# A change to a kernel

A Trainium2 kernel in raw Bass. Each change is traced through the code before it is run; then its result is given, and at the end why.

## The inputs

From the reference program:

~~~python
D_MODEL = 1024
BATCH = 1
SEQ = 512
DEPTH = 2
HEAD_DIM = 64
N_A_LAYERS = DEPTH // 2
N_B_LAYERS = DEPTH - N_A_LAYERS
MAIN_W = (3 * D_MODEL) // 4
DIFF_HEADS = MAIN_W // (2 * HEAD_DIM)
DIFF_W = DIFF_HEADS * 2 * HEAD_DIM
SB_HEADS = MAIN_W // HEAD_DIM
SB_W = SB_HEADS * HEAD_DIM
MEM_HEADS = 4
MEM_LEN = 256
MEM_W = D_MODEL - MAIN_W
MEM_HEAD_DIM = MEM_W // MEM_HEADS
MIX_W = DIFF_W + MEM_W
A_IN = 3 * DIFF_W + MEM_W + MIX_W
B_IN = SB_W + MEM_W + MIX_W
ROPE_DIM = HEAD_DIM // 4
ROPE_THETA = 500000.0
BLOCK = 128
EPS = 1e-6
CHUNK = 64
GM_WIDTH = 1024
GM_GROUPS = 4
GM_BLOCK = 128
MLA_HEADS = 8
MLA_NOPE = 128
MLA_ROPE = 64
MLA_VDIM = 128
MLA_QK_DIM = MLA_NOPE + MLA_ROPE
MLA_Q_RANK = 384
MLA_KV_RANK = 256
MLA_WIDTH = MLA_HEADS * MLA_VDIM
ROPE_THETA_2 = 10000.0
Q_BLOCK = 128
LRU_WIDTH = 1280
LRU_BLOCKS = 16
LRU_BW = LRU_WIDTH // LRU_BLOCKS
LRU_C = 8.0
CONV_W = 4
N_IN = sum(IN_SIZES)
_drawn_inputs = setup_inputs
def setup_inputs(seed=0):
    out = dict(first_inputs(seed))
    for name, value in second_inputs(seed + 1).items():
        if name != "x":
            out[name + "_2"] = value
    return out
def setup_inputs(seed=0):
    import zlib
    import numpy as np
    out = dict(_drawn_inputs(seed))
    spreads = {}
    factors = {'a_q_norm': 4.754,
     'a_k_norm': 4.111,
     'a_lambda_q1': 3.3,
     'a_lambda_k2': 8.0,
     'a_subln': 3.773,
     'kv_norm': 5.679,
     'b_norm': 5.498,
     'mem_norm': 8.0,
     'mem_q_norm': 8.0,
     'mem_k_norm': 8.0,
     'gm_ln_g_2': 40.288,
     'gm_ln_b_2': 42.424,
     'gm_bs_2': 36.8,
     'mla_q_norm_g_2': 23.371,
     'mla_kv_norm_g_2': 22.996,
     'lru_b_a_2': 64.0,
     'lru_b_x_2': 64.0,
     'post_norm_g_2': 23.032,
     'lru_conv_w_2': 4.9,
     'lru_conv_b_2': 8.0,
     'lru_w_a_2': 8.0,
     'lru_w_x_2': 8.0,
     'lru_lambda_2': 8.0,
     'w_proj_c_2': 4.444}
    for name, (base, spread) in spreads.items():
        noise = np.random.default_rng([zlib.crc32(name.encode()), seed]).standard_normal(out[name].shape)
        drawn = base * np.exp(spread * noise) if base else spread * noise
        out[name] = __import__('jax').numpy.asarray(drawn.astype(out[name].dtype))
    for name, factor in factors.items():
        out[name] = (out[name] * factor).astype(out[name].dtype)
    return out
~~~

## The kernel

This version passes the check below. Parts that the changes do not touch are left out, as marked.

~~~python
import math
import numpy as np
import concourse.bass as bass
from concourse import mybir
FP32 = mybir.dt.float32
FP32R = mybir.dt.float32r
INT32 = mybir.dt.int32
BF16 = mybir.dt.bfloat16
ACT = mybir.ActivationFunctionType
ALU = mybir.AluOpType
AX_X = mybir.AxisListType.X
P = 128
SEQ, DM = 512, 1024
KT = DM // P
TB = SEQ // P
HD = 64
MAIN = 768
MT = MAIN // P
# ... lines 19 to 22 left out
LAYERS = 2
LH = 8
QR, KVR = 3, 2
# ... lines 26 to 35 left out
    at, k = 8 * (t // 5), t % 5
# ... lines 37 to 41 left out
LRU = np.array([lru_channel(t, p) for t in range(LT) for p in range(P)])
ACROSS = [(0, 0), (0, 2), (1, 0), (1, 2)]
def names(prefix, n):
    return [f"{prefix}{i}" for i in range(n)]
def first_stream():
    mem = lambda l: names(f"mem{l}.k", 2) + names(f"mem{l}.v", 2)
    out = names("a.q", MT) + names("a.k", MT) + names("a.qm", 2) + names("a.v", 6) + mem(0)
    out += names("a.gate", KT) + names("a.out", KT) + mem(1)
    out += names("b.k", MT) + ["b.v4", "b.v5"] + names("b.v", 4) + names("b.qm", 2) + names("b.q", MT)
    return out + names("b.gate", KT) + names("b.out", KT)
def branch_out(s, blocks):
    out, at = [], 0
    for d in range(KT):
        out.append(f"{s}.merge{d}")
        while at * 8 < blocks * (d + 1):
            out.append(f"{s}.proj{at}")
# ... lines 58 to 64 stand in the diff
        out += [f"u{c}", f"za{c}"]
# ... lines 66 to 71 stand in the diff
def columns(parts):
    at, out = 0, {}
    for name, n in parts:
        out[name] = at
        at += n
# ... lines 77 to 79 left out
LAYER_COLS, N_LAYER = columns([("pre", 8), ("cq", QR), ("ckv", KVR), ("post", 8), ("conv", 4 * LT),
# ... lines 81 to 85 left out
class Signals:
# ... lines 87 to 90 left out
    def sem(self, kind):
        if kind not in self.sems:
            self.sems[kind] = self.nc.alloc_semaphore(f"{self.section}_{kind}")
            self.counts[kind] = 0
        return self.sems[kind]
    def mark(self, kind, *keys):
        sem = self.sem(kind)
        self.counts[kind] += 1
        for key in keys:
            self.plan[key, self.section] = (kind, self.counts[kind])
        return sem, 1
    def after(self, *key):
        if not self.rehearsed:
            return self.sem("rehearsal"), 1
        kind, count = self.rehearsed[key, self.section]
        return self.sem(kind), count
# ... lines 107 to 114 left out
    def mark(self, kind, *keys):
        return self.signals.mark(kind, *[self.named(k) for k in keys])
    def after(self, *key):
        return self.signals.after(*self.named(key))
def build(nc, stream, x_in, mem_in, pos_in, const_in, tables_in, first_in, layer_in, rows_in, ws_in, out, plans):
    base = -(-nc.sbuf_base // 64) * 64
    cursor = [0]
    def place(name, at, shape, dt=FP32):
        size = int(np.prod(shape[1:]))
        assert base + 4 * (at + size) <= nc.sbuf_usable_end, name
        return nc.alloc_sbuf_tensor_at(name, shape, dt, offset=base + 4 * at)
    def sb(name, shape, dt=FP32):
        at = cursor[0]
# ... lines 128 to 133 left out
    at_h = cursor[0]
# ... lines 135 to 138 left out
    at_sq = cursor[0]
# ... lines 140 to 143 left out
    tmp = sb("tmp", [P, SEQ])
# ... lines 145 to 148 left out
    at_raw = cursor[0]
    raw = sb("raw", [P, 2, SEQ])
    nrm = sb("nrm", [P, 2, SEQ])
    rot = sb("rot", [P, 2, SEQ])
    gate = sb("gate", [P, 2, SEQ])
    at_y = cursor[0]
    y = sb("y", [P, LT, 2, SEQ], FP32R)
    at_0 = cursor[0]
    at_1 = at_y + 2 * MT * SEQ + TB * MAIN
    km, vm = place("km", at_1, [P, 2, 2, MEM]), place("vm", at_1 + 1024, [P, 2, 2, MEM])
    qm, yf1 = place("qm", at_1 + 2048, [P, 2, SEQ]), place("yf1", at_1 + 3072, [P, KT, SEQ])
    memraw, mem_inv = place("memraw", at_1 + 7168, [P, KT, MEM]), place("mem_inv", at_1 + 10496, [P, MEM])
    mh = place("mh", at_1 + 3072, [P, KT, 2, MEM], FP32R)
    PT = 1664
    prob1, pt1 = place("prob1", at_raw, [P, 8, SEQ]), place("pt1", at_1 + 7168, [P, 2 * PT])
    pt3 = place("pt3", at_sq, [P, PT])
    q1, k1 = place("q1", at_y, [P, MT, SEQ]), place("k1", at_y + 3072, [P, MT, SEQ])
    v1 = place("v1", at_y + 6144, [P, TB, MAIN])
# ... lines 167 to 174 stand in the diff
    ws, bs = place("ws", at_0 + 8704, [P, 4, P]), place("bs", at_0 + 9216, [P, 4 * P])
    bs_halves, one_row = place("bs_halves", at_raw + 1024, [P, 2, 4 * P], FP32R), place("one_row", at_var, [P, P], FP32R)
    rows = place("rows", at_y + 8 * 2 * SEQ, [P, 2, DM])
    xpad, state = place("xpad", at_raw, [P, 2, 1024]), place("state", at_0 + 4608, [P, LT, SEQ])
    ig = place("ig", at_sq, [P, 4, SEQ])
    late = place("late", at_y, [P, LT, 2, SEQ])
    mixed = place("mixed", at_0 + 4608, [P, KT, SEQ])
    pos = place("pos", at_raw + 3 * SEQ, [P, SEQ])
    def bank(name):
        return nc.alloc_psum_tensor(name, [P, SEQ], FP32)
    proj = [bank("proj0"), bank("proj1")]
    stat, turned = bank("stat"), bank("turned")
    score = [bank("score0"), bank("score1")]
    ptp, mix = bank("ptp"), bank("mix")
    apart = (score + proj, [ptp, turned])
    beside = (score + [turned, proj[1]], [ptp, ptp])
# ... lines 191 to 196 left out
    def lc(l, name, i=0):
        return lcols[:, l, LAYER_COLS[name] + i:LAYER_COLS[name] + i + 1]
# ... lines 199 to 207 left out
    cols_loaded = nc.alloc_semaphore("cols_loaded")
    rows_loaded = nc.alloc_semaphore("rows_loaded")
# ... lines 210 to 220 left out
    def tiles_of(kind):
        return {"diff": [[u] for u in range(DH)], "stick": [[2 * t, 2 * t + 1] for t in range(MT)],
                "mem": [[2 * t, 2 * t + 1] for t in range(2)], "mla": [[2 * t, 2 * t + 1] for t in range(LH // 2)]}[kind]
    def steps_of(kind):
        return [(t, e, i) for t, hs in enumerate(tiles_of(kind)) for i in range(TB) for e in range(len(hs))]
# ... lines 226 to 229 left out
    def run(kind, ahead, now, after):
        steps = steps_of(kind)
        for z in range(-max(d for _, d in ahead), len(steps) + max(d for _, d in after)):
# ... lines 233 to 237 left out
            for f, d in after:
                if 0 <= z - d < len(steps):
                    t, e, i = steps[z - d]
                    if i == TB - 1 and e == len(tiles_of(kind)[t]) - 1:
                        f(t)
    def keys(kind, i):
# ... lines 244 to 253 stand in the diff
        return pt_home(kind, u)[:, at + a:at + b]
    def pt_blocks(kind, u, i, nk):
        wide = SEQ if kind == "mem" else SEQ - P
        if nk == 1:
            return pt_home(kind, u)[:, i * P:i * P + P].unsqueeze(1)
        return pt_home(kind, u)[:, 0:nk * wide].rearrange("p (k q) -> p k q", k=nk)[:, :, i * P:i * P + P] \
            if i * P + P <= wide else pt_last(kind, u, nk, wide)
    def pt_last(kind, u, nk, wide):
        at = SEQ - wide
        return pt_home(kind, u)[:, at:at + nk * wide].rearrange("p (k q) -> p k q", k=nk)[:, :, wide - P:wide]
    def mix_of(kind, e):
        return stat if kind == "mla" and e else mix
# ... lines 266 to 274 stand in the diff
        def __init__(self):
            self.n = dict.fromkeys(("job", "sq", "norm", "turn", "head", "step", "map", "unit", "tile", "gate"), 0)
        def next(self, what):
            self.n[what] += 1
            return self.n[what] - 1
    def sp_program(sp):
# ... lines 281 to 288 left out
        sp.dma_start(gate[:, 0, 0:3 * P], const_in[:, N_KEPT:N_CONST]).then_inc(late_consts, 16)
# ... lines 290 to 304 left out
    def pe_program(pe):
        class Stream:
# ... lines 307 to 310 left out
            def slot(self, name):
                r = self.at[name] % RING
                return lambda a, b: (upper[:, r, a:b], lower[:, r, a:b])
# ... lines 314 to 319 left out
            def finish(self, name):
                self.finish_at(self.at[name] + 1)
# ... lines 322 to 335 left out
        def both(src, tile, a, b):
            return src[:, tile, 0, a:b], src[:, tile, 1, a:b]
# ... lines 338 to 341 left out
        def job_units(S, C, W, pairs, cols=SEQ, at=None, n=0):
            j = C.next("job")
            at = (j % 2 if n < 2 else n) if at is None else at
            bank_ = proj[at] if at < 2 else lru_bank(j, n)
            if at in last_at:
                pe.wait_ge(*S.after("read", last_at[at]))
            last_at[at] = j
            for i, (name, lhsT, rhs, key) in enumerate(pairs):
                W.need(name)
                if key is not None:
                    pe.wait_ge(*S.after(*key))
                begun, ins = products(bank_[:, 0:cols], lhsT, rhs, i == 0, i == len(pairs) - 1)
                if i == 0:
                    release(W, begun)
                    plans["released", j] = W.gone
                if i < len(pairs) - 1:
                    yield
            ins.then_inc(*S.mark("projected", ("job", j)))
        def job(S, C, W, pairs, cols=SEQ, n=0):
            for _ in job_units(S, C, W, pairs, cols, n=n):
                pass
# ... lines 363 to 368 left out
        def full(S, C, W, name, src, key, cols=SEQ, release_=True):
            s = W.slot(name)
            job(S, C, W, [(name, s(k * P, k * P + P), both(src, k, 0, cols), key(k) if key else None)
                          for k in range(KT)], cols)
            if release_:
                W.finish(name)
        def tokens(S, C, W, slots, src, key, width, blocks, first_tile=0, reads=False):
# ... lines 376 to 416 left out
        def squares(S, C, weights, n, cols=SEQ, between=None):
# ... lines 418 to 435 left out
        def heads(S, C, W, jobs, rotate, cols=SEQ, together=None):
            n0 = C.n["head"]
# ... lines 438 to 461 left out
        def attention(S, C, kind, score_ops, value, after=(), gates=None):
            width = P if kind in ("diff", "mla") else HD
            scores4, ptps = beside if gates else apart
            b0, s0, tile0 = C.n["map"], C.n["step"], C.n["tile"]
            for j in (1, 2):
                pe.wait_ge(*S.after("read", C.n["job"] - j))
            if C.n["turn"]:
                pe.wait_ge(*S.after("turned_used", C.n["turn"] - 1))
# ... lines 470 to 475 stand in the diff
                        b = C.next("map")
                        if b - b0 >= 4:
                            pe.wait_ge(*S.after("score_used", b - 4))
                        opened.append((b, *score_ops(t, h, i, m, n)))
                for y_ in range(len(opened[0][1])):
                    for b, ops, mask in opened:
                        ins = mm(scores4[b % 4][:, 0:n], *ops[y_], y_ == 0, y_ == len(ops) - 1 and mask is None)
                        if mask is None:
                            ins.then_inc(*S.mark("scored", ("score", b)))
                for b, _, mask in opened:
                    if mask is not None:
                        mm(scores4[b % 4][:, n - P:n], mask_of("ident"), mask, False, True)\
                            .then_inc(*S.mark("scored", ("score", b)))
            def now(z, t, e, i):
                s = C.next("step")
                pe.wait_ge(*S.after("prob", s))
                back = 1 if gates else 2
                if s >= back:
                    pe.wait_ge(*S.after("pt", s - back))
                src = prob2[:, s % 4, :] if kind == "mla" else prob1[:, 2 * (s % 4) + (kind == "stick"), :]
                for kb in range(keys(kind, i) // P):
                    ins = nc.tensor.transpose(ptps[s % 2][:, kb * P:kb * P + P], src[:, kb * P:kb * P + P],
# ... lines 498 to 507 left out
            def mixing():
# ... lines 509 to 512 left out
                if tile:
                    pe.wait_ge(*S.after("mix_used", tile - 1))
# ... lines 515 to 529 left out
            pe.wait_ge(*S.after("score_used", C.n["map"] - 1))
        S, C = first, Counts()
        W = Stream()
# ... lines 533 to 540 left out
        for l, s in enumerate("ab"):
# ... lines 542 to 567 left out
            gates = gate_jobs(S, C, W, names(s + ".gate", KT))
# ... lines 569 to 577 left out
            if s == "a":
                attention(S, C, "diff", diff_ops, lambda t, e, kb: v1[:, kb, t * P:t * P + P],
                          [(lambda t: squares(S, C, c("ones"), 1), 2)], gates)
            else:
                attention(S, C, "stick", stick_ops, lambda t, e, kb: v1[:, kb, t * P + HD * e:t * P + HD * e + HD],
                          gates=gates)
            pe.wait_ge(*S.after("heads_ready", s))
            pe.wait_ge(*S.after("heads_ready", f"m{l}"))
            pe.wait_ge(*S.after("vm", l, 1))
            attention(S, C, "mem", mem_ops, lambda t, e, kb, l=l: vm[:, l, kb, t * P + HD * e:t * P + HD * e + HD],
                      gates=gates)
            squares(S, C, c("ones"), KT,
                    between=lambda d: full(S, C, W, f"{s}.out{d}", y, lambda k: ("y", s, k)))
        for l in range(LAYERS):
            S = layers[l]
            W.enter(LAYER, NF + l * NL)
            hkey = lambda k: ("h", k)
            group(S, C, W, names("cq", QR) + ["ckv0"], h, hkey)
            squares(S, C, c("ones"), QR)
            full(S, C, W, "ckv1", h, hkey)
            squares(S, C, c("ones"), KVR)
# ... lines 599 to 617 stand in the diff
                    up(QR * t, QR, 0)
# ... lines 619 to 642 stand in the diff
                        w = W.slot(f"{s}.proj{n // 8}")
                        pairs.append((f"{s}.proj{n // 8}", w(n % 8 * P, n % 8 * P + P), both(y, k, 0, SEQ),
                                      ("y", s, k) if d == 0 else None))
                    job(S, C, W, pairs)
                    after = [f"{s}.proj{blocks * (d + 1) // 8}", f"{s}.merge{d + 1}"] if d < KT - 1 else []
                    W.finish_at(min([W.at[n] for n in after] or [W.at[f"{s}.proj{blocks - 1}"] + 1]))
            out_and_merge("b", KT)
            for g in range(2):
                tokens(S, C, W, names("gv", 8)[4 * g:4 * g + 4], h, None, 512, TB)
            def mixed_tokens(d):
# ... lines 653 to 656 left out
                for half in range(2):
                    row = bs_halves[0:1, half, d // 2 * P:d // 2 * P + P]
                    mm(score[d % 2][:, :].rearrange("p (n q) -> p n q", n=TB), one_row[0:1, :],
                       row.unsqueeze(1).broadcast_to((1, TB, P)), half == 0, False)
                for n in range(TB):
# ... lines 662 to 674 left out
            def lru_gates(half):
# ... lines 676 to 684 left out
                for g in range(2):
                    jobs = []
                    for k in range(4):
# ... lines 688 to 691 left out
                        begun, _ = products(jobs[k][1], w, both(y, t0 + k, 0, SEQ), True, False)
# ... lines 693 to 706 left out
                def across(pairs, start, stop):
                    for n, (g, k) in pairs:
                        w = block(12 + n)
                        for term, (u, v) in enumerate(TERMS):
                            for low in range(2):
                                rows_ = slice(HD * low, HD * low + HD)
                                j, bank_ = jobs[(g + low) % 2]
# ... lines 714 to 724 left out
                pairs = list(enumerate(ACROSS))
# ... lines 726 to 739 left out
            for d in range(KT):
                pairs = []
# ... lines 742 to 754 left out
    def act_program(act):
# ... lines 756 to 772 left out
        def squares(S, C, srcs, scale, cols=SEQ, jobs=False):
# ... lines 774 to 785 left out
        def root(S, C, scale, cols=SEQ):
# ... lines 787 to 800 left out
        def heads(S, C, n, cols=SEQ, together=False):
            for i in range(n + 1):
                if i < n:
                    j, k, t = next_job(S, C), C.next("head"), C.next("sq")
                    bank_ = token_bank(j, i if together and i < 4 else 0)
# ... lines 806 to 816 left out
        def take(S, C, dst, func=ACT.Copy, cols=SEQ, keys_=(), waits=(), block=0, bank_=None, used=True, **more):
            j = next_job(S, C)
            if func != ACT.Copy:
                loaded[0] = None
            act.wait_ge(*S.after("job", j))
            for key in waits:
                act.wait_ge(*S.after(*key))
            src = token_bank(j, block) if bank_ is None else bank_
            nc.scalar.activation(dst, src[:, 0:cols], func, **more)\
                .then_inc(*S.mark("taken", *([("read", j)] if used else []), *keys_))
        def take_gate(S, C, func, block=0):
            g = C.next("gate")
            take(S, C, gate[:, g % 2, :], func, keys_=[("gate", g)], block=block,
                 waits=[("gate_used", g - 2)] if g >= 2 else [])
        def attention(S, C, kind, after=((lambda t: None, 1),), gates=None):
            scores4, ptps = beside if gates else apart
            scale = (P + HD) ** -0.5 if kind == "mla" else HD ** -0.5
            s0, b0 = C.n["step"], C.n["map"]
# ... lines 835 to 839 left out
            def breaks(z, t, e, i):
                s, b, n = s0 + z, b0 + z, keys(kind, i)
                free(s)
                act.wait_ge(*S.after("score", b))
# ... lines 844 to 847 left out
            def exps(z, t, e, i):
# ... lines 849 to 851 left out
                for m in range(maps(kind)):
                    b = b0 + z * maps(kind) + m
# ... lines 854 to 858 left out
            def now(z, t, e, i):
                s, u = C.next("step"), u0 + unit_of(kind, t, e)
                act.wait_ge(*S.after("ptp", s))
                homes = 2 if kind == "diff" else 3
# ... lines 863 to 866 left out
                nc.scalar.activation(dst, ptps[s % 2][:, 0:nk * P].rearrange("p (k q) -> p k q", k=nk), ACT.Copy)\
                    .then_inc(*S.mark("pt_copied", ("pt", s)))
                if gates and z and gate_done(kind, z - 1) is not None:
                    gates(gate_done(kind, z - 1))
            ahead = [(breaks, 3)] if kind == "stick" else [(exps, 2)]
# ... lines 872 to 878 stand in the diff
            C.n["map"] += maps(kind) * len(steps_of(kind))
        S, C = first, Counts()
        act.wait_ge(consts_loaded, 16 * N_CONSTS)
        act.wait_ge(*S.after("eps"))
        def memory(l):
            heads(S, C, 2, MEM)
            for b in range(2):
                take(S, C, vm[:, l, b, :], cols=MEM, keys_=[("vm", l, b)], block=b)
# ... lines 887 to 900 left out
        nc.scalar.activation(rot[:, 0, :], rot[:, 0, :], ACT.Sin).then_inc(*S.mark("sines", ("cos",)))
        nc.scalar.activation(rot[:, 1, :], rot[:, 1, :], ACT.Sin).then_inc(*S.mark("sines", ("sin",)))
# ... lines 903 to 946 left out
        act.dma_start(rot[:, :, :], tables_in).then_inc(cols_loaded, 16)
        for l in range(LAYERS):
            S, loaded[0] = layers[l], None
            for n in range(QR + KVR):
                j, t = next_job(S, C), C.next("sq")
                bank_ = token_bank(j, n if n < 4 else 0)
                act.wait_ge(*S.after("job", j))
                nc.scalar.activation(craw[:, n, :], bank_[:, :], ACT.Copy)\
# ... lines 955 to 957 left out
                nc.scalar.activation(sq[:, t % 2, :], bank_[:, :], ACT.Square)\
                    .then_inc(*S.mark("squared", ("sq", t), ("read", j)))
                if n in (QR - 1, QR + KVR - 1):
                    root(S, C, 1.0 / (P * (QR if n == QR - 1 else KVR)))
            head0 = C.n["head"]
            def take_head():
# ... lines 964 to 986 stand in the diff
            out_and_merge()
            for g in range(2):
                for b in range(TB):
                    take(S, C, gv[:, b, g * 512:g * 512 + 512], keys_=[("gv_raw", b, g)], block=b)
            for b in range(TB):
# ... lines 992 to 995 left out
            for d in range(KT):
                take(S, C, raw[:, d % 2, :], keys_=[("u", d)], waits=[("u_used", d - 2)] if d >= 2 else [])
                take_gate(S, C, ACT.Silu)
# ... lines 999 to 1007 left out
            for t in range(LT):
                take(S, C, xpad[:, t % 2, 3:3 + SEQ], keys_=[("xraw", t)],
                     waits=[("xraw_used", t - 2)] if t >= 2 else [("u_used", KT - 1)])
            act.wait_ge(*S.after("rates"))
            act.wait_ge(*S.after("std_used", C.n["norm"] - 1))
            for half in range(2):
                t0 = 5 * half
                for n in range(10):
                    t = t0 + (n % 4 if n < 8 else 4)
                    bank_ = lru_bank(C.n["job"], n)
                    if n in (0, 1, 2, 3, 8):
                        take(S, C, state[:, t, :], ACT.Sigmoid, keys_=[("r", t)], bias=lc(l, "b_a", t), bank_=bank_)
                    else:
                        take(S, C, ig[:, t % 4, :], ACT.Sigmoid, keys_=[("ig", t)],
                             waits=[("gx", t - 4)] if t >= 4 else [], bias=lc(l, "b_x", t), bank_=bank_)
# ... lines 1023 to 1043 left out
            for t in range(LT):
                take(S, C, sq[:, t % 2, :], ACT.Silu, keys_=[("z_gate", t)], waits=[("z_gate_used", t - 2)] if t >= 2 else [])
# ... lines 1046 to 1059 left out
    def dve_program(dve):
        chain = [0]
        def link(S, ins, *keys_):
            chain[0] += 1
            ins.then_inc(*S.mark("vector", ("v", chain[0]), *keys_))
            dve.wait_ge(*S.after("v", chain[0]))
        step = link
        def inverse(S, C, cols=SEQ):
# ... lines 1068 to 1075 left out
        def scaled(o, src, gain, s):
            return nc.vector.scalar_tensor_tensor(out=o, in0=src, scalar=gain, in1=s, op0=ALU.mult, op1=ALU.mult)
        def split(S, dst, src, *keys_):
            link(S, nc.vector.tensor_copy(dst[:, 0, :], src))
            link(S, nc.vector.tensor_tensor(dst[:, 1, :], src, dst[:, 0, :].bitcast(FP32), ALU.subtract), *keys_)
# ... lines 1081 to 1083 left out
        def norm_in(S, C, dst, src, gain, tag, inv=None, cols=SEQ, keep=None, free=None, aside=lambda k: None):
# ... lines 1085 to 1108 left out
        def heads(S, C, dsts, gains, rotated, ready, cols=SEQ):
            for _ in head_units(S, C, dsts, gains, rotated, ready, cols):
                pass
        def head_units(S, C, dsts, gains, rotated, ready, cols=SEQ):
            n0 = C.n["head"]
# ... lines 1114 to 1125 left out
        def attention(S, C, kind, finish, aside=lambda z: None, gates=False):
            scores4, ptps = beside if gates else apart
            scale = (P + HD) ** -0.5 if kind == "mla" else HD ** -0.5
            s0, b0 = C.n["step"], C.n["map"]
# ... lines 1130 to 1139 left out
            def maxima(z_, t, e, i):
                for m in range(maps(kind)):
# ... lines 1142 to 1144 left out
                    dve.wait_ge(*S.after("score", b))
# ... lines 1146 to 1165 left out
            if kind == "stick":
                ahead = [(sticks, 2)]
            elif kind == "diff":
                ahead = [(maxima, 2), (weights, 1)]
            else:
                ahead = [(maxima, 3), (weights, 1)]
            def now(z, t, e, i):
                C.next("step")
                aside(z)
# ... lines 1175 to 1181 stand in the diff
            dve.wait_ge(*S.after("silu", *key))
            link(S, nc.vector.tensor_tensor(dst, mix[:, :], dst, ALU.mult), ("mix_used", tile))
        def gated_pair(S, t, tile):
# ... lines 1185 to 1191 stand in the diff
        step(S, nc.vector.memset(small[:, 1:2], -0.5 * EPS), ("eps",))
        dve.wait_ge(consts_loaded, 16 * N_CONSTS)
        for n in range(4):
            dve.wait_ge(x_loaded[n], 16)
        norm_in(S, C, h, x, lambda k: fc("a_norm", k), ("a",))
# ... lines 1197 to 1200 left out
        link(S, nc.vector.tensor_copy(masks[:, P:4 * P], gate[:, 0, 0:3 * P]))
# ... lines 1202 to 1228 left out
        for l, s in enumerate("ab"):
# ... lines 1230 to 1261 left out
            def diff_finish(t, tile):
                m, sd = inverse(S, C)
                link(S, scaled(tmp[:, :], mix[:, :], small[:, 13:14], sd), ("mix_used", tile), ("std_used", m))
                dve.wait_ge(*S.after("silu", "a", t))
# ... lines 1266 to 1275 left out
            if s == "a":
                attention(S, C, "diff", diff_finish, gates=lambda t: None)
            else:
                attention(S, C, "stick", stick_finish, gates=by_gate)
            def split_main(z, s=s):
                if z % 2 == 1 and z // 2 < MT:
                    split(S, y[:, z // 2, :, :], yf1[:, z // 2, :], ("y", s, z // 2))
            attention(S, C, "mem", lambda t, tile: gated(S, yf1[:, MT + t, :], tile, s, MT + t), split_main, lambda t: None)
            for k in range(MT, KT):
                split(S, y[:, k, :, :], yf1[:, k, :], ("y", s, k))
            for k in range(KT):
                j = C.next("job")
                dve.wait_ge(*S.after("job", j))
                step(S, nc.vector.tensor_tensor(x[:, k, :], x[:, k, :], proj[j % 2][:, :], ALU.add),
                     ("read", j), ("x", s, k))
                if s == "a":
                    if k == 0:
                        dve.wait_ge(mem_loaded, 32)
                    mem_tile(1, k)
        next_norm(S, C)
# ... lines 1296 to 1303 stand in the diff
                    m, sd = inverse(S, C)
                    for k in (range(QR) if n == QR - 1 else range(QR, QR + KVR)):
                        dve.wait_ge(*S.after("craw", k))
                        gain = lc(l, "cq", k) if k < QR else lc(l, "ckv", k - QR)
                        link(S, scaled(craw[:, k, :], craw[:, k, :], gain, sd), ("std_used", m))
                        split(S, y[:, k, :, :], craw[:, k, :], ("c", k))
            C.next("job")
            n = C.next("head")
            dve.wait_ge(*S.after("nrm", n))
            rotate(S, C, n, kr[:, :], ("tails_ready",))
            C.n["job"] += 2 * TB + LH
            for t in range(LH // 2):
                C.next("job")
# ... lines 1317 to 1336 stand in the diff
                    g, j = C.next("gate"), C.next("job")
                    dve.wait_ge(*S.after("gate", g))
                    dve.wait_ge(*S.after("job", j))
                    if s == "b":
                        step(S, nc.vector.tensor_tensor(merged[:, d, :], proj[j % 2][:, :], gate[:, g % 2, :], ALU.mult),
                             ("read", j), ("gate_used", g), ("merged", d))
                    else:
                        link(S, nc.vector.tensor_tensor(tmp[:, :], proj[j % 2][:, :], gate[:, g % 2, :], ALU.mult),
                             ("read", j), ("gate_used", g))
                        link(S, nc.vector.tensor_tensor(merged[:, d, :], merged[:, d, :], tmp[:, :], ALU.add),
# ... lines 1347 to 1354 left out
            C.n["job"] += 2 * TB
            for b in range(TB):
# ... lines 1357 to 1369 left out
            for d in range(KT):
# ... lines 1371 to 1376 left out
                dve.wait_ge(*S.after("gate", g))
# ... lines 1378 to 1437 left out
    with nc.Block() as block:
        @block.sync
        def _(sp):
            sp_program(sp)
        @block.gpsimd
        def _(pool):
            pool_program(pool)
        @block.tensor
        def _(pe):
            pe_program(pe)
        @block.scalar
        def _(act):
            act_program(act)
        @block.vector
        def _(dve):
# ... lines 1453 to 1492 left out
def lay_out(a):
# ... lines 1494 to 1505 left out
    put(f, "a.v", np.concatenate([token_tiles(win[:, 1536:2048]), token_tiles(win[:, 2048:2304])]))
    put(f, "a.qm", full_tiles(win[:, 2304:2560]))
    put(f, "a.gate", full_tiles(win[:, 2560:]))
    put(f, "a.out", full_tiles(a["a_w_out"][0]))
    put(f, "b.k", full_tiles(kv[:, :768]))
    put(f, "b.v", np.concatenate([token_tiles(kv[:, 768:1280]), token_tiles(kv[:, 1280:])]))
    put(f, "b.q", full_tiles(bin_[:, :768]))
    put(f, "b.qm", full_tiles(bin_[:, 768:1024]))
    put(f, "b.gate", full_tiles(bin_[:, 1024:]))
# ... lines 1515 to 1517 left out
    for l in range(LAYERS):
        f = {}
        u, v, za, cq, ckv, kr, zb, xc, zc, ga, gb, gc = np.split(a["w_in_2"][l], np.cumsum(sizes)[:-1], axis=1)
        put(f, "cq", full_tiles(cq))
        put(f, "ckv", full_tiles(ckv))
        f["kr"] = full_tiles(np.concatenate([kr, kr], 1))[0]
        uq = a["mla_w_uq_2"][l].reshape(QR, P, LH, 192)
        ukv = a["mla_w_ukv_2"][l].reshape(KVR, P, LH, 256)
# ... lines 1526 to 1533 stand in the diff
        put(f, "u", full_tiles(u))
        put(f, "za", full_tiles(za))
        put(f, "xc", full_tiles(xc[:, LRU]))
        put(f, "zc", full_tiles(zc[:, LRU]))
        blocks = []
        for half in range(2):
            at = [slice(P * (5 * half + t), P * (5 * half + t) + P) for t in range(5)]
            wide = []
            for name in ("lru_w_a_2", "lru_w_x_2"):
                w = np.zeros((LW, LW), np.float32)
                for b in range(LW // LB):
                    w[b * LB:b * LB + LB, b * LB:b * LB + LB] = a[name][l, b]
                wide.append(w[LRU][:, LRU])
            for w in wide:
                blocks += [w[at[t], at[t]] for t in range(4)]
                blocks.append(np.concatenate([w[at[4], at[t]][32 * t:32 * t + 32] for t in range(4)], 0))
            blocks += [w[at[4], at[4]] for w in wide]
            blocks += [np.concatenate([wide[(g + low) % 2][at[k + low], at[4]][HD * low:HD * low + HD] for low in range(2)], 0)
                       for g, k in ACROSS]
        put(f, "lg", packed(blocks))
# ... lines 1554 to 1588 left out
    for _ in range(2):
# ... lines 1590 to 1594 left out
~~~

## The check

Each version is built for the chip and then run in the instruction-level simulator with its race detector on. The run must end, and the outputs must be finite and agree with the reference within bounds. A version can fail by a data race, a semaphore race, a deadlock, NaN or inf, wrong values, a read of memory that it has not written, or a refusal by the build. The simulator fills memory that was never written with NaN and refuses most reads of bytes that still belong to an earlier tile.

## Change 1, to the kernel above

~~~diff
--- before.py
+++ after.py
@@ -58,7 +58,8 @@
             at += 1
     return out
 def layer_stream():
-    out = names("cq", QR) + names("ckv", KVR) + ["kr"] + names("zb", LH) + names("uv", 2) + names("up", 7)
+    out = names("cq", QR) + names("ckv", KVR) + ["kr", "zb0", "zb1"] + names("uv", 2) + names("up", 4)
+    out += ["zb2", "up4", "up5", "zb3", "up6", "up7"] + names("zb", LH)[4:]
     out += branch_out("b", 8)
     out += names("gv", 8)
     for c in range(KT):
@@ -66,6 +67,13 @@
     out += branch_out("a", 8)
     out += names("xc", LT) + names("lg", 4) + names("c.merge", KT) + names("zc", LT) + names("c.proj", LT)
     return out + names("wo", KT)
+def up_slot(b):
+    return divmod(b if b < 42 else b + 6, 8)
+def beside_latent():
+    gate = lambda t: [(2, None)] * 3 + [(2, ("zb", t))]
+    pair = lambda p: [(3, ("q", 2 * p)), (3, ("q", 2 * p + 1)), (2, ("k", 2 * p)), (2, ("k", 2 * p + 1))]
+    return gate(2) + pair(2) + gate(3) + pair(3) + gate(4) + gate(5) + gate(6) + gate(7)
+BESIDE_LATENT = beside_latent()
 FIRST, LAYER = first_stream(), layer_stream()
 NF, NL = len(FIRST), len(LAYER)
 SLOTS = NF + LAYERS * NL
@@ -167,8 +175,10 @@
     yf2, kept = place("yf2", at_0, [P, KT, SEQ]), place("kept", at_0 + 4096, [P, SEQ])
     qr = place("qr", at_0 + 4608, [P, 4, SEQ])
     craw, prob2 = place("craw", at_0 + 6656, [P, QR + KVR, SEQ]), place("prob2", at_0 + 6656, [P, 4, SEQ])
-    qn, kn = place("qn", at_h, [P, LH, SEQ]), place("kn", at_h + 4096, [P, LH, SEQ])
-    pt2 = place("pt2", at_y, [P, 3 * PT])
+    pt2 = [place("pt2a", at_sq, [P, PT]), place("pt2b", at_raw, [P, PT]), place("pt2c", at_raw + PT, [P, PT])]
+    qk = [[place("qk0", at_0 + 8704, [P, SEQ]), place("qk1", at_0 + 9216, [P, SEQ]), place("qk2", at_y + 9728, [P, SEQ]),
+           place("qk3", at_0 + 4096, [P, SEQ])],
+          [place("qk4", at_raw + 2 * PT, [P, SEQ]), place("qk5", at_sq + PT, [P, SEQ]), yf2[:, 6, :], yf2[:, 7, :]]]
     kr, v2 = place("kr", at_y + 5120, [P, SEQ]), place("v2", at_y + 5632, [P, TB, DM])
     merged = place("merged", at_0, [P, KT, SEQ])
     gv = place("gv", at_0 + 4608, [P, TB, DM])
@@ -244,10 +254,16 @@
         return MEM if kind == "mem" else P * (i + 1)
     def maps(kind):
         return 2 if kind == "diff" else 1
+    def qn(hd):
+        return qk[hd // 2 % 2][hd % 2]
+    def kn(hd):
+        return qk[hd // 2 % 2][2 + hd % 2]
+    def b_gate(t):
+        return yf2[:, t, :] if t < 6 else qk[0][t - 6][:, :]
     def pt_home(kind, u):
         n = u % (2 if kind == "diff" else 3)
         if kind == "mla":
-            return pt2[:, PT * n:PT * n + PT]
+            return pt2[n][:, :]
         return pt3[:, :] if n == 2 else pt1[:, PT * n:PT * n + PT]
     def pt_cols(kind, u, kb, a, b):
         at = (SEQ if kind == "mem" else SEQ - P) * kb
@@ -266,9 +282,13 @@
     def gates_of(kind):
         return {"diff": MT, "stick": MT, "mem": KT - MT}[kind]
     def gate_units(kind, z):
+        if kind == "mla":
+            return sum(n for n, _ in BESIDE_LATENT[:z + 1])
         steps = {"diff": 4 * MT, "stick": 8 * MT, "mem": 8}[kind]
         return min(8 * gates_of(kind) * (z + 1) // steps, 8 * gates_of(kind))
     def gate_done(kind, z):
+        if kind == "mla":
+            return BESIDE_LATENT[z][1]
         done = gate_units(kind, z) // 8
         return done - 1 if done > (gate_units(kind, z - 1) // 8 if z else 0) else None
     class Counts:
@@ -470,6 +490,8 @@
             def scores(z, t, e, i):
                 if e:
                     return
+                if kind == "mla" and i == 0:
+                    pe.wait_ge(*S.after("qk", t))
                 n, opened = keys(kind, i), []
                 for h in range(len(tiles_of(kind)[t])):
                     for m in range(maps(kind)):
@@ -599,19 +621,22 @@
             full(S, C, W, "kr", h, None)
             C.next("head")
             turn(S, C, c("swap_b"), C.n["head"] - 1)
-            for t in range(LH):
+            for t in range(2):
                 full(S, C, W, f"zb{t}", h, None)
             for g in range(2):
                 tokens(S, C, W, [f"uv{g}"], y, (lambda k: ("c", k)) if g == 0 else None, 512, TB, QR)
-            def up(n0, n, first_in_):
+            def up_units(b0, n, first_in_, at=None):
                 pairs = []
                 for k in range(n):
-                    s = W.slot(f"up{(n0 + k) // 8}")
-                    pairs.append((f"up{(n0 + k) // 8}", s((n0 + k) % 8 * P, (n0 + k) % 8 * P + P),
-                                  both(y, first_in_ + k, 0, SEQ), None))
-                job(S, C, W, pairs)
-                if (n0 + n) // 8 > n0 // 8:
-                    W.finish(f"up{(n0 + n) // 8 - 1}")
+                    r, a = up_slot(b0 + k)
+                    w = W.slot(f"up{r}")
+                    pairs.append((f"up{r}", w(a * P, a * P + P), both(y, first_in_ + k, 0, SEQ), None))
+                yield from job_units(S, C, W, pairs, at=at)
+                if up_slot(b0 + n)[0] > r:
+                    W.finish(f"up{r}")
+            def up(b0, n, first_in_):
+                for _ in up_units(b0, n, first_in_):
+                    pass
             n0 = C.n["head"]
             for t in range(LH // 2 + 1):
                 if t < LH // 2:
@@ -619,24 +644,39 @@
                     C.next("head")
                 if t:
                     turn(S, C, c("swap_b"), n0 + t - 1)
-            for t in range(LH):
-                up(12 + QR * t, QR, 0)
-            for t in range(LH):
-                up(36 + KVR * t, KVR, QR)
-            W.finish("up6")
-            pe.wait_ge(*S.after("heads_ready"))
+            for t in range(2):
+                for e in range(2):
+                    up(12 + 10 * t + QR * e, QR, 0)
+                for e in range(2):
+                    up(18 + 10 * t + KVR * e, KVR, QR)
+            def beside_units():
+                for _, item in BESIDE_LATENT:
+                    if item is None:
+                        continue
+                    what, t = item
+                    if what == "zb":
+                        s = W.slot(f"zb{t}")
+                        yield from job_units(S, C, W, [(f"zb{t}", s(k * P, k * P + P), both(h, k, 0, SEQ), None)
+                                                       for k in range(KT)], at=0)
+                        W.finish(f"zb{t}")
+                    elif what == "q":
+                        yield from up_units(12 + 10 * (t // 2) + QR * (t % 2), QR, 0, 0)
+                    else:
+                        yield from up_units(18 + 10 * (t // 2) + KVR * (t % 2), KVR, QR, 0)
+                    yield
             pe.wait_ge(*S.after("values_ready"))
             pe.wait_ge(*S.after("tails_ready"))
             def mla_ops(t, e, i, m, n):
                 hd, lo = 2 * t + e, HD * e
-                return [(qn[:, hd, i * P:i * P + P], kn[:, hd, 0:n]),
+                return [(qn(hd)[:, i * P:i * P + P], kn(hd)[:, 0:n]),
                         (qr[lo:lo + HD, t, i * P:i * P + P], kr[lo:lo + HD, 0:n])], mask_of("chunk")
             pe.wait_ge(*S.after("sums_used", C.n["norm"] - 1))
-            attention(S, C, "mla", mla_ops, lambda t, e, kb: v2[:, kb, (2 * t + e) * P:(2 * t + e) * P + P])
+            attention(S, C, "mla", mla_ops, lambda t, e, kb: v2[:, kb, (2 * t + e) * P:(2 * t + e) * P + P],
+                      gates=beside_units())
             pe.wait_ge(*S.after("mix_used", C.n["tile"] - 1))
             def out_and_merge(s, blocks):
                 for d in range(KT):
-                    full(S, C, W, f"{s}.merge{d}", h, (lambda k: ("h2", k)) if s == "b" and d == 0 else None, release_=False)
+                    full(S, C, W, f"{s}.merge{d}", h, None, release_=False)
                     pairs = []
                     for k in range(blocks):
                         n = blocks * d + k
@@ -872,7 +912,7 @@
             u0 = C.n["unit"]
             if u0:
                 act.wait_ge(*S.after("unit", u0 - 1))
-            if kind in ("stick", "mem"):
+            if kind in ("stick", "mem", "mla"):
                 act.wait_ge(*S.after("std_used", C.n["norm"] - 1))
             run(kind, ahead, now, after)
             C.n["unit"] += len(tiles_of(kind)) * len(tiles_of(kind)[0])
@@ -964,23 +1004,44 @@
                 k = C.next("head")
                 take(S, C, nrm[:, k % 2, :], keys_=[("nrm", k)], waits=[("nrm_used", k - 2)] if k >= head0 + 2 else [])
             take_head()
-            for t in range(LH):
-                take(S, C, yf2[:, t, :], ACT.Silu, keys_=[("silu", "b", t)])
+            for t in range(2):
+                take(S, C, b_gate(t), ACT.Silu, keys_=[("silu", "b", t)])
             for g in range(2):
                 for b in range(TB):
                     take(S, C, v2[:, b, g * 512:g * 512 + 512], keys_=[("values_ready",)], block=b)
             for t in range(LH // 2):
                 take_head()
-            for t in range(LH):
-                take(S, C, qn[:, t, :])
-            for t in range(LH):
-                take(S, C, kn[:, t, :], keys_=[("heads_ready",)])
-            attention(S, C, "mla")
+            for t in range(2):
+                for hd in (2 * t, 2 * t + 1):
+                    take(S, C, qn(hd)[:, :])
+                for hd in (2 * t, 2 * t + 1):
+                    take(S, C, kn(hd)[:, :], keys_=[("qk", t)])
+            map0 = C.n["map"]
+            def latent_beside(item):
+                what, t = item
+                if what == "zb":
+                    old = [("score", map0 + 23)] if t >= 6 else []
+                    if t % 2 == 0:
+                        take(S, C, b_gate(t), bank_=proj[0], keys_=[("b_raw", t)], waits=old)
+                        return
+                    take(S, C, b_gate(t), ACT.Silu, bank_=proj[0], keys_=[("silu", "b", t)], waits=old)
+                    act.wait_ge(*S.after("b_raw", t - 1))
+                    nc.scalar.activation(b_gate(t - 1), b_gate(t - 1), ACT.Silu).then_inc(*S.mark("taken", ("silu", "b", t - 1)))
+                    return
+                old = ("score", map0 + 8 * (t // 2) - 9)
+                if what == "q":
+                    take(S, C, qn(t)[:, :], bank_=proj[0], waits=[old])
+                else:
+                    take(S, C, kn(t)[:, :], bank_=proj[0], waits=[old], keys_=[("qk", t // 2)])
+            attention(S, C, "mla", gates=latent_beside)
+            latent_beside(BESIDE_LATENT[-1][1])
             def out_and_merge():
                 for d in range(KT):
                     take_gate(S, C, ACT.Sigmoid)
                     next_job(S, C)
             act.wait_ge(*S.after("unit", C.n["unit"] - 1))
+            if l < LAYERS - 1:
+                act.dma_start(rot[:, :, :], tables_in).then_inc(cols_loaded, 16)
             act.dma_start(rows[:, :, :], rows_in[l, :, :, :]).then_inc(rows_loaded, 16)
             act.dma_start(ws[:, :, :], ws_in[l, :, 0:4, :]).then_inc(rows_loaded, 16)
             act.dma_start(bs[:, :], ws_in[l, :, 4:8, :].rearrange("p a n -> p (a n)")).then_inc(rows_loaded, 16)
@@ -1175,7 +1236,7 @@
                 if gates and z and gate_done(kind, z - 1) is not None:
                     gates(gate_done(kind, z - 1))
             run(kind, ahead, now,
-                [(lambda t: finish(t, C.next("tile")), 3 if kind == "diff" else 1)])
+                [(lambda t: finish(t, C.next("tile")), {"diff": 3, "mla": 2}.get(kind, 1))])
             C.n["map"] += maps(kind) * len(steps_of(kind))
         def gated(S, dst, tile, *key):
             dve.wait_ge(*S.after("mix", tile))
@@ -1185,7 +1246,7 @@
             dve.wait_ge(*S.after("mix", tile))
             for e in range(2):
                 dve.wait_ge(*S.after("silu", "b", 2 * t + e))
-                link(S, nc.vector.tensor_tensor(yf2[:, 2 * t + e, :], mix_of("mla", e)[:, :], yf2[:, 2 * t + e, :], ALU.mult),
+                link(S, nc.vector.tensor_tensor(yf2[:, 2 * t + e, :], mix_of("mla", e)[:, :], b_gate(2 * t + e), ALU.mult),
                      *([("mix_used", tile)] if e else []))
         S, C = first, Counts()
         step(S, nc.vector.memset(small[:, 0:1], EPS))
@@ -1296,8 +1357,7 @@
         for l in range(LAYERS):
             S = layers[l]
             norm_in(S, C, h, x, lambda k: lc(l, "pre", k), (), (None, kept[:, :]))
-            if l == 0:
-                dve.wait_ge(cols_loaded, 16)
+            dve.wait_ge(cols_loaded, 16 * (l + 1))
             for n in range(QR + KVR):
                 C.next("job")
                 if n in (QR - 1, QR + KVR - 1):
@@ -1317,20 +1377,17 @@
                 n = C.next("head")
                 rotate(S, C, n, qr[:, t, :], ("tails_ready",))
             C.n["job"] += 2 * LH
-            b0 = C.n["map"]
-            def again(z):
-                t, i = z // TB, z % TB
-                if t % 2 == 0 and t and i < 2:
-                    again_tile(t // 2 - 1 + 4 * i)
-            def again_tile(k):
-                dve.wait_ge(*S.after("score", b0 + (2 * (k % 4) + 2) * TB - 1))
-                link(S, scaled(tmp[:, :], x[:, k, :], lc(l, "pre", k), kept[:, :]))
-                split(S, h[:, k, :, :], tmp[:, :], ("h2", k))
-            attention(S, C, "mla", lambda t, tile: gated_pair(S, t, tile), again)
-            again_tile(3)
-            again_tile(7)
-            for k in range(KT):
+            last_up = C.n["job"] - 5
+            def split_b(k):
                 split(S, y[:, k, :, :], yf2[:, k, :], ("y", "b", k))
+            def early(z):
+                if z in (19, 20, 21, 22, 27):
+                    if z == 19:
+                        dve.wait_ge(*S.after("job", last_up))
+                    split_b(z - 19 if z < 27 else 4)
+            attention(S, C, "mla", lambda t, tile: gated_pair(S, t, tile), early, gates=lambda t: None)
+            for k in range(5, KT):
+                split_b(k)
             def out_and_merge(s):
                 for d in range(KT):
                     C.next("job")
@@ -1526,8 +1583,10 @@
         for g in range(2):
             f[f"uv{g}"] = ukv[:, :, 4 * g:4 * g + 4, 128:].transpose(1, 0, 2, 3).reshape(P, SLOT)
         blocks = [uq[k, :, 2 * t:2 * t + 2, 128:].reshape(P, P) for t in range(LH // 2) for k in range(QR)]
-        blocks += [uq[k, :, t, :128] for t in range(LH) for k in range(QR)]
-        blocks += [ukv[k, :, t, :128] for t in range(LH) for k in range(KVR)]
+        for t in range(LH // 2):
+            blocks += [uq[k, :, hd, :128] for hd in (2 * t, 2 * t + 1) for k in range(QR)]
+            blocks += [ukv[k, :, hd, :128] for hd in (2 * t, 2 * t + 1) for k in range(KVR)]
+        blocks[42:42] = [np.zeros((P, P), np.float32)] * 6
         put(f, "up", packed(blocks))
         put(f, "zb", full_tiles(zb))
         put(f, "gv", np.concatenate([token_tiles(v[:, :512]), token_tiles(v[:, 512:])]))
~~~

### Trace

1. The hunks, in diff order.
   - `layer_stream`: only `zb0`, `zb1` precede `uv` and `up`; `zb2`, `zb3` are interleaved with `up`, and the rest follow `up7`.
   - `up_slot`, `BESIDE_LATENT`: a schedule of latent jobs.
   - Placement: `pt2` becomes three pieces (`at_sq`, `at_raw`, `at_raw+PT`); `qk` gets eight 512-word pieces; `qn`, `kn` leave `at_h`.
   - `b_gate(t)`: `yf2` for t<6, otherwise `qk[0][t-6]`.
   - `gate_units`/`gate_done`: an mla branch.
   - PE: a `("qk", t)` wait; `up_units`; `beside_units` on `proj[0]`; the `h2` and `heads_ready` waits dropped.
   - ACT: a `std_used` wait for mla; `latent_beside`; a reload of `rot` by DMA.
   - DVE: finish lag 2; `gated_pair` reads `b_gate`; `cols_loaded` at 16*(l+1); `again` removed; `split_b` done early.
   - `lay_out`: reordered `up` blocks plus six zero blocks.

2. Does the schedule have the right length? `steps_of("mla")` gives 4 tiles × 4 × 2 = 32 steps. `BESIDE_LATENT` has six gates of 4 entries and two pairs of 4, 32 entries. A `zb` item needs 7 inner yields plus one, 8 units, and 2+2+2+2 = 8. A `q` has 3 pairs: 2+1 = 3. A `k` has 2: 1+1 = 2. ACT handles items 0..30 at z=1..31, and `latent_beside(BESIDE_LATENT[-1][1])` handles item 31. The counts agree.

3. Do the weight slots match? `up` block b≥42 goes to b+6. Pairs start at 12+10t: 12, 22, 32, 42; pair 3 maps to 48..57, slots 6 and 7. `blocks[42:42]` inserts six zeros, giving 58 blocks over 8 slots, while the stream has `up0`..`up3`, `zb2`, `up4`, `up5`, `zb3`, `up6`, `up7`. Pair 2 uses blocks 32..41, slots 4 and 5; at b0+n=42 `up_slot` gives 6 > 5, so `up5` is finished before `zb3`. For k7, 56+2 = 58 is still slot 7; `zb4` then follows and finishing it moves past `up7`, as far as the printed `finish_at` call shows. The order is consistent.

4. Does the early split overwrite live `c` tiles? `y` tiles 0..4 hold `c`. The last four jobs are zb4..zb7, so `last_up = C.n["job"] - 5` is k7's job, and DVE waits for it at z=19. Inputs: `gated_pair(0)` runs near z=9, `gated_pair(1)` near 17, `gated_pair(2)` near 25; tiles 0..3 are split from z=19 and tile 4 at 27. Each is finished earlier on DVE through `link`. Tiles 5..7 lie on `kr` and part of `v2`, and are written after the `mix` of the last latent tile. This closes.

5. Are the `qk` pieces free when written? In words, with `at_0 = at_y + 10240`: qk0 is at_0+8704..9216, qk1 9216..9728, qk2 at_y+9728..10240 (just past `v2`, which ends at 5632+4096 = 9728), qk3 is `kept`. `craw` spans 6656..9216, so qk0 lies on its tile 4; the split marking `("c", 4)` precedes the uv products, which precede the job ACT copies. For pair 2, `old` is score map0+7, the last of pair 0; for pair 3, `old` is map0+15. Gates 6 and 7 into qk0 and qk1 wait for map0+23, the last score of pair 2. These close. qk5 reaches at_sq+2176; the allocations after `at_sq` are left out, so nothing rests on that.

6. What of `rot` under `pt2c` (at_raw+1664..3328)? ACT reloads `rot` after the last `unit`, and DVE waits 16*(l+1). On layer 0 the initial load gives 16 and the reload 32. The tile's readers are PE transposed-probability products, which that wait follows.

7. The same tail of ACT issues three further loads: `act.wait_ge(*S.after("unit", C.n["unit"] - 1))`, then `rows`, then `act.dma_start(ws[:, :, :], ...)` and `act.dma_start(bs[:, :], ...)`. `ws` is placed at `at_0 + 8704`, `[P, 4, P]`, words 8704..9216; `bs` at `at_0 + 9216`, 512 words. These are exactly qk0 and qk1. What do those words hold then? `b_gate(6)` is `qk[0][0]` and `b_gate(7)` is `qk[0][1]`: the gates of the last tile. Has DVE finished with them?

8. The readers: `gated_pair` for t=3 does `dve.wait_ge(*S.after("mix", tile))`, then waits `silu b 6`, reads `b_gate(6)`, then `silu b 7` and reads `b_gate(7)`, marking `mix_used` on the second. ACT's only wait before the DMAs is `unit`. Its printed use is to allow a `pt` home to be rewritten, so it stands for PE's products of that unit; the marking line is left out. DVE's read begins only after `mix`, also from those products. `mix_used` is waited on by PE, not by ACT, between the attention and the DMAs. Nothing printed orders DVE's read of qk0/qk1 before the DMA write.

9. Is there another edge to close it? `latent_beside(("zb", 7))` writes `b_gate(7)` with Silu, then rewrites `b_gate(6)` in place with `.then_inc(*S.mark("taken", ("silu", "b", 6)))`. ACT never waits on that mark before issuing the `ws` DMA. The Trainium skill's DMA page states that semaphore waits happen on the issuing sequencer before dispatch and that the DMA engines merely consume queues; so a DMA on the ACT queue is not held for the preceding ACTIVATE's completion. The activation's write and the DMA's write to qk0 are therefore also unordered. Waiting for `unit` does not help: that increment does not depend on the gates. Before the change, words 8704..9728 had no reader in the mla tail (`prob2` ends at 8704, and the gates lay in `yf2`), so `unit` sufficed.

10. Remaining places. `gates` makes the mla banks `score0, score1, turned, proj1`, with `ptp` for both steps and `proj0` for jobs; `mix` and `stat` hold the results. PE waits for the last two jobs' reads and the last `turned_used`. `h` is no longer overwritten by `qn`/`kn`, so dropping `h2` closes. The added `("qk", t)` wait gets its increment from the `kn` takes, pair 3's at item 15, before scores of tile 3 start near z=22. No cycle appears. All `take` operands are legal PSUM reads by ScalarE.

11. Weighing: schedule, slots and splits hold. The fault is the load of `ws` and `bs` over the last two gates, unordered against DVE's reads and against ACT's own in-place Silu, on each layer. Wrong gate values may follow, but the unordered access is what the race detector meets first. The forecast is a data race at the end of the first latent attention.

Verdict before the run: it fails with a data race (chance of passing: 6 in 100).

### Result

The version failed with a data race.

~~~text
RaceCondition: Single-core race (core 0)
WRITE(ws_100) without proper synchronization with prior op READ(qk0_90) which is DVE instruction #970, but this WRITE is only synchronized with DVE instructions through #969. The current op is SDMA packets on HWDGE queue of Activation (qActDynamicHW) engines 0,1,2,3,4,5,6,7,8,9,10,11,12,13,14,15 (#4 on engine 0).
Prior Instruction I-20108 : DVE TensorTensor wait:S[run_taken]>=88 out=[dt.float32@yf2_82_set+3072:[[4096, 128], [1, 512]]] in=[dt.float32@mix_set:[[512, 128], [1, 512]], dt.float32@qk0_90_set:[[512, 128], [1, 512]]] op=AluOpType.mult  update:S[run_vector]++1
Current Instruction I-15840 : ACT DMACopy out=[dt.float32@ws_100_set:[[512, 128], [1, 512]]] in=[dt.float32@ws_in_set:[[1024, 128], [1, 512]]] queue=qActDynamicHW mode=Copy oob_is_err=True cce_op=AluOpType.bypass single_packet=False ant_dge_precooked=True  update:S[rows_loaded]+=16
~~~

## Trying a fix

Step 8 found it: `ws` lies on `qk0`, and its DMA is ordered only through DVE #969, while #970 is `gated_pair` reading `b_gate(6)`. `bs` over `qk1` has the same gap. ACT must wait for DVE; the existing `("y", "b", KT - 1)` covers both reads.

~~~diff
--- before.py
+++ after.py
@@ -1044,4 +1044,5 @@
                 act.dma_start(rot[:, :, :], tables_in).then_inc(cols_loaded, 16)
             act.dma_start(rows[:, :, :], rows_in[l, :, :, :]).then_inc(rows_loaded, 16)
+            act.wait_ge(*S.after("y", "b", KT - 1))
             act.dma_start(ws[:, :, :], ws_in[l, :, 0:4, :]).then_inc(rows_loaded, 16)
             act.dma_start(bs[:, :], ws_in[l, :, 4:8, :].rearrange("p a n -> p (a n)")).then_inc(rows_loaded, 16)
~~~

The mark ends `split_b(7)`, after both gate reads, which themselves waited for both Silu writes; so `ws` and `bs` follow every access to `qk0` and `qk1`. Those DVE instructions need nothing that ACT does later, so no cycle arises, and no count or space changes. The remaining risk is a second hidden fault: the left-out neighbours of `qk5`, the `rot` reload, or layer 1. The printed placements look ordered, so passing is likelier than not. Chance of passing: 77 in 100.

The patched version passed the check.

The run confirms the patched order in the simulator; it was not run on a chip. The wait cures the fault but adds more order than needed: it also covers the three splits after the last `gated_pair`. The `rows` load stays ahead of it, but `ws`, `bs` and ACT's first merge gate now come after those splits. No run tested the `bs` side alone.

## Why change 1 failed

A load that refills words must be ordered after the compute instructions that read them, whichever engine runs those; the rule comes from the message. The `unit` wait covered the readers that the old layout had: the gates then lay in `yf2`, which no load here overwrites, and nothing in the latent tail read the words of `ws` and `bs`.

A chip would be exposed too: the Trainium skill's DMA page says that only the issuing sequencer's waits hold a DMA back, so the load can replace a gate before it is read. Not run.

The trace in hindsight. Steps 7 and 8 decided it: they found `ws` on `qk0` and the unordered read that the message names. Step 8 is false in "ACT's only wait before the DMAs is `unit`". The last `latent_beside` also waits for its job, for score `map0+23` and for `b_raw` 6; none of them follows the DVE reads.

Step 9's second pair, ACT's own in-place Silu against the load, is not in the message. The patched version lacks it, because DVE waits for both `silu` marks before it marks `("y", "b", KT - 1)`. The message names `qk0` only; the `bs` load over `qk1` is unnamed and closed by the same wait.

Step 8 leaned on the left-out line of the `unit` mark; step 5 rested nothing on the left-out allocations after `at_sq`. The pass bears out step 10's "No cycle appears", in the simulator.

To carry over. When a change moves a tensor onto words that a later DMA refills, check that the waits before that DMA cover every new reader and writer of those words, not only those that the old layout had there.
